# A change to a kernel

A Trainium2 kernel in raw Bass. Each change is traced through the code before it is run; then its result is given, and at the end why.

## The inputs

From the reference program:

~~~python
D_MODEL = 2048
BATCH = 1
SEQ = 256
DEPTH = 1
Q_BLOCK = 128
SWA_HEADS = 8
SWA_KV_HEADS = 2
SWA_HEAD_DIM = 64
SWA_WINDOW = 128
SB_HEADS = 4
SB_HEAD_DIM = 128
NSA_HEADS = 8
NSA_KV_HEADS = 2
NSA_HEAD_DIM = 64
CMP_BLOCK = 32
CMP_STRIDE = 16
CMP_HIDDEN = 256
SEL_BLOCK = 64
SEL_TOPK = 8
NSA_WINDOW = 512
D_FF = -(-8 * D_MODEL // (3 * 256)) * 256
NEG = -1e30
SEL_FORCE = 1e9
RMS_EPS = 1e-6
IN_SPLITS = (
    SWA_HEADS * SWA_HEAD_DIM, SWA_KV_HEADS * SWA_HEAD_DIM, SWA_KV_HEADS * SWA_HEAD_DIM,
    SB_HEADS * SB_HEAD_DIM, SB_HEADS * SB_HEAD_DIM, SB_HEADS * SB_HEAD_DIM,
    NSA_HEADS * NSA_HEAD_DIM,
    NSA_KV_HEADS * NSA_HEAD_DIM, NSA_KV_HEADS * NSA_HEAD_DIM,
    NSA_KV_HEADS * NSA_HEAD_DIM, NSA_KV_HEADS * NSA_HEAD_DIM,
    NSA_KV_HEADS * NSA_HEAD_DIM, NSA_KV_HEADS * NSA_HEAD_DIM,
    3 * NSA_HEADS,
    3 * D_MODEL,
)
N_IN = sum(IN_SPLITS)
kernel_name = "hybrid_swa_stickbreak_nsa_block"
_drawn_inputs = setup_inputs
def setup_inputs(seed: int = 0) -> dict:
    key = jax.random.key(seed)
    ks = jax.random.split(key, 20)
    f32 = jnp.float32
    def nrm(k, shape, fan_in):
        return jax.random.normal(k, shape, f32) * (fan_in ** -0.5)
    def gain(k, shape):
        return 1.0 + 0.02 * jax.random.normal(k, shape, f32)
    cmp_in = CMP_BLOCK * NSA_HEAD_DIM
    w_a = SWA_HEADS * SWA_HEAD_DIM
    w_b = SB_HEADS * SB_HEAD_DIM
    w_c = NSA_HEADS * NSA_HEAD_DIM
    return {
        "x": jax.random.normal(ks[0], (BATCH, SEQ, D_MODEL), f32),
        "norm_mix": gain(ks[1], (DEPTH, D_MODEL)),
        "w_in": nrm(ks[2], (DEPTH, D_MODEL, N_IN), D_MODEL),
        "swa_sinks": 0.5 * jax.random.normal(ks[3], (DEPTH, SWA_HEADS), f32),
        "cmp_pe_k": 0.1 * jax.random.normal(ks[4], (DEPTH, CMP_BLOCK, NSA_HEAD_DIM), f32),
        "cmp_w1_k": nrm(ks[5], (DEPTH, cmp_in, CMP_HIDDEN), cmp_in),
        "cmp_w2_k": nrm(ks[6], (DEPTH, CMP_HIDDEN, NSA_HEAD_DIM), CMP_HIDDEN),
        "cmp_pe_v": 0.1 * jax.random.normal(ks[7], (DEPTH, CMP_BLOCK, NSA_HEAD_DIM), f32),
        "cmp_w1_v": nrm(ks[8], (DEPTH, cmp_in, CMP_HIDDEN), cmp_in),
        "cmp_w2_v": nrm(ks[9], (DEPTH, CMP_HIDDEN, NSA_HEAD_DIM), CMP_HIDDEN),
        "w_branch_swa": nrm(ks[10], (DEPTH, w_a, D_MODEL), w_a),
        "w_branch_sb": nrm(ks[11], (DEPTH, w_b, D_MODEL), w_b),
        "w_branch_nsa": nrm(ks[12], (DEPTH, w_c, D_MODEL), w_c),
        "w_out": nrm(ks[13], (DEPTH, D_MODEL, D_MODEL), D_MODEL),
        "norm_ffn": gain(ks[14], (DEPTH, D_MODEL)),
        "w_gate": nrm(ks[15], (DEPTH, D_MODEL, D_FF), D_MODEL),
        "w_up": nrm(ks[16], (DEPTH, D_MODEL, D_FF), D_MODEL),
        "w_down": nrm(ks[17], (DEPTH, D_FF, D_MODEL), D_FF),
        "norm_final": gain(ks[18], (D_MODEL,)),
    }
def setup_inputs(seed=0):
    import zlib
    import numpy as np
    out = dict(_drawn_inputs(seed))
    spreads = {}
    factors = {'norm_mix': 4.566,
     'swa_sinks': 21.219,
     'cmp_pe_k': 8.0,
     'cmp_pe_v': 2.958,
     'norm_ffn': 4.038,
     'norm_final': 8.078}
    for name, (base, spread) in spreads.items():
        noise = np.random.default_rng([zlib.crc32(name.encode()), seed]).standard_normal(out[name].shape)
        drawn = base * np.exp(spread * noise) if base else spread * noise
        out[name] = jnp.asarray(drawn.astype(out[name].dtype))
    for name, factor in factors.items():
        out[name] = (out[name] * factor).astype(out[name].dtype)
    return out
~~~

## The kernel

This version passes the check below. Parts that the changes do not touch are left out, as marked.

~~~python
from contextlib import ExitStack
import concourse.bass as bass
from concourse import mybir
F32 = mybir.dt.float32
F32R = mybir.dt.float32r
ALU = mybir.AluOpType
ACT = mybir.ActivationFunctionType
AX_X = mybir.AxisListType.X
P = 128
TT = 2
S = TT * P
D = 2048
KD = D // P
W = 512
NC_D = D // W
FF = 5632
KF = FF // P
NC_F = FF // W
HD = 64
HEADS = 8
PAIRS = HEADS // 2
SB_HEADS = 4
N_CMP = 15
NP_CMP = 16
MLP_W = 256
EPS = 1e-6
NEG = -1.0e35
SCALE = 0.125
SB_SCALE = float(128) ** -0.5
QA, KA, VA = 0, 512, 640
QB, KB, VB = 768, 1280, 1792
QC, KCMP, VCMP, KSEL, VSEL, KWIN, VWIN = 2304, 2816, 2944, 3072, 3200, 3328, 3456
GC, NGC = 3584, 24
GATES = 3608
N_PROJ = GATES
WQ = 480
UK = 2
RING = 4
UPC = KD // UK
N_QKV = -(-N_PROJ // WQ)
U_MIX = N_QKV * UPC
U_OUT = U_MIX + 12 * UPC + 12 * 2
U_FFN = U_OUT + NC_D * UPC
LAG = 3
Q4 = W // 2
HALVES = ((0, 6), (6, NC_F))
KH = 4 * max(b - a for a, b in HALVES)
SEVEN = (0, 1, 2, 4, 5, 7)
# ... lines 49 to 55 stand in the diff
MOVING, STATIONARY = 128, 192
X_PIECES = [(0, W // 2), (W // 2, W)] + [(_c * W, (_c + 1) * W) for _c in range(1, NC_D)]
GATE_COL = [GATES + 2 * D, GATES, GATES + D]
def mix_plan():
    plan, u = [], U_MIX
    for g in range(12):
        plan.append(("gate", g, u))
        u += UPC
        if g >= 5:
            plan.append(("branch", g - 5, u))
            u += 2
    for b in range(7, 12):
        plan.append(("branch", b, u))
        u += 2
    assert u == U_OUT
    return plan
MIX = mix_plan()
CHUNKS = [("qkv", c, c * UPC, UPC) for c in range(N_QKV)]
CHUNKS += [(k, i, u, {"gate": UPC, "branch": 2}[k]) for k, i, u in MIX]
CHUNKS += [("out", c, U_OUT + c * UPC, UPC) for c in range(NC_D)]
Q_FFN = len(CHUNKS)
def ffn_plan():
    plan = []
    for h, (a, b) in enumerate(HALVES):
        for i in range(a, b):
            g, up = ([(what, i, j) for j in range(UPC)] for what in ("gate", "up"))
            plan += g[0:5] if i == a else [last[4], g[0], g[1], g[2], last[5], last[6], last[7], g[3], g[4]]
            plan += [up[0], g[5], g[6], up[1], g[7], up[2], up[3]]
            last = up
        d = [[("down", (h, c), j) for j in range(2 * (b - a))] for c in range(NC_D)]
        plan += [d[0][0], last[4], d[0][1], last[5], d[0][2], last[6], last[7]] + d[0][3:] + d[1] + d[2] + d[3]
    return plan
FFN = ffn_plan()
U_END = U_FFN + len(FFN)
AT = {entry: U_FFN + n for n, entry in enumerate(FFN)}
GATE_END = {AT["gate", i, UPC - 1]: i for i in range(NC_F)}
GATE_END_0 = AT["gate", 0, UPC - 1]
UP_END = {AT["up", i, UPC - 1]: i for i in range(NC_F)}
ACT_T_AT = {AT[("down", (h, 0), 5) if i == b - 1 else ("gate", i + 1, 5)]: i
            for h, (a, b) in enumerate(HALVES) for i in range(a, b)}
ACT_LO_AT = {v if i + 1 in (b for _, b in HALVES) else v + LAG: i for v, i in ACT_T_AT.items()}
KD_H = [2 * (b - a) for a, b in HALVES]
DOWN_END = {AT["down", (h, c), KD_H[h] - 1]: (h, c) for h in range(2) for c in range(NC_D)}
LAST_DOWN = (1, NC_D - 1)
LAST_BANK = 6
CHUNK_OF = {}
for _q, (_k, _i, _u, _n) in enumerate(CHUNKS):
    for _j in range(_n):
        CHUNK_OF[_u + _j] = (_q, _j)
def gate_by_sevens(q):
    return q < Q_FFN and CHUNKS[q][0] == "gate" and CHUNKS[q][1] in GATES_BY_SEVENS
def by_sevens(h, c):
    return c in DOWN_COLS[h]
def folded(h, c):
    return sum((g, b) <= (h, c) for g in range(2) for b in DOWN_COLS[g])
def is_seven(u):
    if U_MIX <= u < U_OUT:
        q, j = CHUNK_OF[u]
        return gate_by_sevens(q) and j in GATE_SEVEN
    if not U_FFN <= u < U_END:
        return False
    what, i, j = FFN[u - U_FFN]
    if what == "down":
        return by_sevens(*i) and j in DOWN_SEVEN[i[0]]
    return what == "up" and j in SEVEN
SEVENS = [u for u in range(U_MIX, U_END) if is_seven(u)]
N_SEVEN = {u: n for n, u in enumerate(SEVENS)}
# ... lines 123 to 129 stand in the diff
    return next(h for h, (a, b) in enumerate(HALVES) if a <= i < b)
MLP_AT = [4, 6]
MLP_PIECE = 4
N_PIECE = KD // MLP_PIECE
BRANCH_END = {i: u + 1 for k, i, u in MIX if k == "branch"}
CMP = 8
N_SOFT = 13
def soft(i):
    if i < CMP:
        return ("sel", "win")[i % 2], i // 2
    return ("cmp", None) if i == CMP else ("swa", i - CMP - 1)
def soft_slot(i):
    return 9 + 3 * i if i <= CMP else 12 + 3 * i
SOFT_AT = {soft_slot(i): i for i in range(N_SOFT)}
PROBS_T_AT = {soft_slot(i) + 5: i for i in range(N_SOFT)}
VALUES_AT = {soft_slot(i) + 6: i for i in range(N_SOFT)}
PREP = [(0, "c", KCMP, 0), (1, "c", VCMP, 1), (2, "q", QC, 0), (3, "q", QC, 1), (4, "k", KSEL, 0), (5, "k", KWIN, 1),
        (34, "q", QA, 0), (35, "q", QA, 1), (36, "k", KA, 0),
        (50, "sq", QB, 0), (51, "sq", QB, 1), (52, "sk", KB, 0), (53, "sk", KB, 1)]
PREP_AT = {p[0]: n for n, p in enumerate(PREP)}
NSA_GATES_SLOT = 3
DVE_OUT = [(NC_D - 1, 0), (0, NC_D - 1)]
ACT_OUT = [(1, 2), (1, 2)]
def stick_slot(h, step):
    return 76 + 6 * h + step
STICK = {}
for _h in range(SB_HEADS):
    for _s in (0, 5, 9):
        STICK.setdefault(stick_slot(_h, _s), []).append((_h, _s))
def merge_T_at(m):
    return BRANCH_END[2 * NC_D + m] + LAG
def out_T_at(m):
    return U_OUT + (m + 1) * UPC - 1 + LAG
def evac_engine(q):
    return "act" if CHUNKS[q][0] == "gate" and not gate_by_sevens(q) else "dve"
def gates_folded(q):
    return sum(gate_by_sevens(p) for p in range(q + 1))
def evac_count(q):
    return sum(evac_engine(r) == evac_engine(q) for r in range(q + 1))
def width(u):
    return min(WQ, N_PROJ - u // UPC * WQ) if u < U_MIX else W
def landed(u):
    units = range(u % RING, u + 1, RING)
    twice = [v for v in units if v in CHUNK_OF and CHUNKS[CHUNK_OF[v][0]][0] == "branch"
             and CHUNKS[CHUNK_OF[v][0]][1] < 2 * NC_D]
    return 16 * (len(units) + len(twice))
def slope(h):
    return 2.0 ** -(h + 1)
def head(pr, a):
    return pr + PAIRS * a
def build_layer(nc, x_in, norm_mix, w_in, sinks, pe_k, w1_k, w2_k, pe_v, w1_v, w2_v,
                w_br_a, w_br_b, w_br_c, w_out, norm_ffn, w_gate, w_up, w_down, norm_final, out):
    ctx = ExitStack()
    with ctx:
        top = [nc.sbuf_base + (MOVING - nc.sbuf_base) % LINE]
        def at(name, shape, offset, dt=F32):
            return nc.alloc_sbuf_tensor_at(name, [P] + shape, dt, offset=offset)
        def place(name, shape, dt=F32):
            n = 4
            for s in shape:
                n *= s
            n = (n + 31) // 32 * 32
# ... lines 192 to 204 left out
        X = place("x", [TT, D])
# ... lines 206 to 268 left out
        second = proj_at + tile + (STATIONARY - proj_at - tile) % LINE
        hS_at = (proj_at, second, proj_at + c_cols)
        assert GATE_SEVEN is None or len(GATE_SEVEN) <= 3
        hS = [at("h_sums_%d" % n, [2, 4, P], hS_at[n], F32R) for n in range(len(GATE_SEVEN))]
        h_total = [at("h_sums_%d_whole" % n, [4, P], hS_at[n] + 16 * P) for n in range(len(GATE_SEVEN))]
        gate_t_sum = at("gate_weight_sums", [3, Q4], proj_at + 32 * P)
        h_both = at("h_two_blocks", [2, S], second + 32 * P)
        gate_u_two = at("gate_sum_1_6", [Q4], proj_at + c_cols + 32 * P)
        last_at = proj_at + tile + c_cols
        last_at += (MOVING - last_at) % LINE
        gate_ext_lo = at("gate_weight_sums_lo", [3, Q4], last_at, F32R)
        assert last_at + 12 * Q4 <= proj_at + 2 * tile
        ext_at = mid + 8 * KD * S + (MOVING - STATIONARY) % LINE
        ext_hi = at("weight_sums_hi", [2, 3, Q4], ext_at, F32R)
        ext_lo = at("weight_sums_lo", [2, 3, Q4], ext_at + 2 * 3 * 4 * Q4, F32R)
        assert ext_at + 4 * 3 * 4 * Q4 <= nc.sbuf_top
        h_sb = at("h2_two_blocks", [2, 2, P], low + 8 * KD * S)
        h_sum = at("h2_sums", [2, 4, P], low + 8 * KD * S + 4 * 4 * P)
        gfin = at("norm_final", [D], mid)
        def sum_buffer(u):
            return t_sum if u >= U_FFN else gate_t_sum
        def ext_buffer(u):
            e = N_SEVEN[u] % 2
            return ext_hi[:, e, :, :], gate_ext_lo[:, :, :] if u < U_FFN and e == 1 else ext_lo[:, e, :, :]
        xs = X[:, :, :].rearrange("p t d -> p (t d)")
        qT = xs[:, 0:1024].rearrange("p (r s) -> p r s", r=PAIRS)
        q_rows = xs[:, 2048:3072].rearrange("p (t r a d) -> p t r a d", t=TT, r=PAIRS, a=2)
        kT = [xs[:, 1024 + S * n:1024 + S * (n + 1)] for n in range(2)]
        blkT = xs[:, 3072:4096].rearrange("p (k m c) -> p k m c", k=KD, m=2)
        sqT = xs[:, 2048:3072].rearrange("p (h s) -> p h s", h=SB_HEADS)
        skT = xs[:, 3072:4096].rearrange("p (h s) -> p h s", h=SB_HEADS)
        rows = sig[:, 0, 0, :].rearrange("p (a c) -> p a c", a=4)
        yacc = merged[:, 0, 0:PAIRS * S].rearrange("p (r s) -> p r s", r=PAIRS)
        w1 = [t.rearrange("p (k c) -> p k c", k=KD)
              for t in (merged[:, :, :].rearrange("p t d -> p (t d)"),
                        sig[:, 2:6, :, :].rearrange("p g t w -> p (g t w)"))]
        s_z = sc[:, 0, 1, :]
        s_ln = sc[:, 1, 0, :]
        s_sp = sc[:, 1, 1, :]
        s_arg = pT[:, 0, 0, :]
        s_surv = pT[:, 0, 1, :]
        s_w = pT[:, 1, 0, :]
        bank = [ctx.enter_context(nc.psum_tensor(f"bank{i}", [P, W], F32)) for i in range(8)]
        def sem(name):
            return ctx.enter_context(nc.semaphore(name))
        raw_ready = [sem(f"raw_ready{i}") for i in range(RING)]
        hi_ready = sem("hi_ready")
        first_hi_ready = sem("first_hi_ready")
        lo_ready = sem("lo_ready")
        unit_used = sem("unit_used")
        emptied = {"act": sem("emptied_by_act"), "dve": sem("emptied_by_dve")}
        x_ready = [sem(f"x_ready{i}") for i in range(len(X_PIECES))]
        norm_row_ready = sem("norm_row_ready")
        rows_ready = sem("rows_ready")
        ident_ready = sem("ident_ready")
        gains_full = sem("gains_full")
        gains_ready = sem("gains_ready")
        t_full = sem("transposes_full")
        t_hi = sem("transposed_hi")
        t_lo = sem("transposed_lo")
        squares = sem("squares")
        mean_ready = sem("mean_ready")
        root_ready = sem("root_ready")
        rstd_ready = sem("rstd_ready")
        x_again = sem("x_again")
        consts_ready = sem("consts_ready")
        zeros_ready = sem("zeros_ready")
        w2_ready = sem("w2_ready")
        sinks_ready = sem("sinks_ready")
        prep_full = sem("prep_full")
        prep_done = sem("prep_done")
        q_rows_ready = sem("q_rows_ready")
        nsa_gates = sem("nsa_gates_ready")
        w1_ready = [sem("w1_k_ready"), sem("w1_v_ready")]
        fold_ready = sem("fold_ready")
        sums_full = sem("mlp_sums_full")
        sums_read = sem("mlp_sums_read")
        hidT_full = sem("hiddenT_full")
        hidT_ready = sem("hiddenT_ready")
        mlp_down = sem("mlp_down")
        cmp_ready = sem("compressed_ready")
        scores_full = sem("scores_full")
        scores_sb = sem("scores_masked")
        exps = sem("exps")
        probs = sem("probs")
        probsT_full = sem("probsT_full")
        probsT = sem("probsT")
        values_full = sem("values_full")
        values_read = sem("values_read")
        z_full = sem("stick_z_full")
        z_ready = sem("stick_z_ready")
        z_ln = sem("stick_ln")
        z_sp = sem("stick_softplus")
        z_spm = sem("stick_softplus_masked")
        z_cum = sem("stick_cum_full")
        z_arg = sem("stick_arg")
        z_surv = sem("stick_surv")
        z_w = sem("stick_weights")
        z_val = sem("stick_values_full")
        h_copied = sem("h2_blocks_copied")
        h_summed = sem("h2_summed")
        h_sum_hi = sem("h2_sums_hi_ready")
        h_sum_lo = sem("h2_sums_ready")
        w_summed = sem("weights_summed")
        ext_hi_ready = sem("weight_sums_hi_ready")
        ext_ready = sem("weight_sums_ready")
        hT_summed = sem("hT_summed")
        hT_sum_hi = sem("hT_sums_hi_ready")
        hT_sum_lo = sem("hT_sums_ready")
        gate_copied = sem("gate_products_copied")
        gate_folded = sem("gate_products_folded")
        a_summed = sem("act_summed")
        a_sum_hi = sem("act_sums_hi_ready")
        a_sum_lo = sem("act_sums_ready")
        down_copied = sem("down_products_copied")
        down_folded = sem("down_products_folded")
        silu_ready = sem("silu_ready")
        p_copied = sem("products_copied")
        up_emptied = sem("up_banks_emptied")
        act_full = sem("act_rows_ready")
        aT_full = sem("actT_full")
        aT_hi = sem("actT_hi_ready")
        added = sem("result_added")
        tile0_full = sem("token_tile0_full")
        tile1_half_full = sem("token_tile1_half_full")
        aT_lo = sem("actT_ready")
        gfin_ready = sem("gfin_ready")
        gained = sem("gained")
        scaled = {"dve": sem("scaled_by_dve"), "act": sem("scaled_by_act")}
# ... lines 398 to 411 left out
        x_b = x_in.rearrange("(t p) d -> p t d", p=P)
# ... lines 413 to 418 left out
        def _(sp):
# ... lines 420 to 450 left out
            def xload(n):
                cols = slice(X_PIECES[n][0], X_PIECES[n][1])
                sp.dma_start(X[:, :, cols], x_b[:, :, cols]).then_inc(x_ready[n], 16)
# ... lines 454 to 472 left out
            for u in range(U_FFN, U_END):
                what, i, j = FFN[u - U_FFN]
                free(u - RING + 1)
                if what == "down":
# ... lines 477 to 480 left out
            for t in range(TT):
                for n in range(NC_D // 2):
                    for name, c in (("dve", DVE_OUT[t][n]), ("act", ACT_OUT[t][n])):
                        if (t, n, name) == (TT - 1, NC_D // 2 - 1, "act"):
                            continue
                        sp.wait_ge(scaled[name], t * NC_D // 2 + n + 1)
                        sp.dma_start(out_b[:, t, c * W:(c + 1) * W], X[:, t, c * W:(c + 1) * W]).then_inc(stored, 16)
            sp.wait_ge(stored, 16 * TT * NC_D)
        @block.gpsimd
        def _(pool):
            def select(t, pattern, base, cm, op, fill):
                return pool.affine_select(out=t, in_=t, compare_op=op, fill=fill, base=base,
                                          pattern=pattern, channel_multiplier=cm)
            link(pool, "pool", pool.memset(ident[:, :], 0.0))
            select(ident[:, :], [[-1, P]], 0, 1, ALU.not_equal, 1.0).then_inc(ident_ready, 1)
            pool.iota(negdist[:, 0:P], pattern=[[1, P]], base=0, channel_multiplier=-1,
                      allow_small_or_imprecise_dtypes=True)
            pool.iota(negdist[:, P:3 * P], pattern=[[1, S]], base=-P, channel_multiplier=-1,
                      allow_small_or_imprecise_dtypes=True)
            link(pool, "pool", pool.iota(nd_c[:, :, :], pattern=[[-P, TT], [NP_CMP, NP_CMP]], base=31,
                                         channel_multiplier=-1, allow_small_or_imprecise_dtypes=True))
            select(nd_c[:, :, :], [[P, TT], [-NP_CMP, NP_CMP]], -31, 1, ALU.is_ge, NEG)
            select(negdist[:, 0:P], [[-1, P]], 0, 1, ALU.is_ge, NEG)
            link(pool, "pool", select(negdist[:, P:3 * P], [[-1, S]], P, 1, ALU.is_ge, NEG))
            pool.tensor_copy(negdist_w[:, 0:P], negdist[:, 0:P])
            pool.affine_select(out=negdist_w[:, P:3 * P], in_=negdist[:, P:3 * P], compare_op=ALU.is_ge, fill=NEG,
                               base=-1, pattern=[[1, S]], channel_multiplier=-1)
            for h in range(HEADS):
                pool.tensor_scalar(bias_c[:, :, h, :], nd_c[:, :, :], slope(head(h // 2, h % 2)), None, ALU.mult)
            pool.memset(valid_c[:, :, :], 1.0)
            pool.memset(strict[:, :], 1.0)
            pool.memset(later[:, :], 1.0)
            pool.memset(ones[:, :], 1.0)
            pool.memset(kcz[:, :, :], 0.0)
            link(pool, "pool", pool.memset(head_mask[:, :], 1.0))
            select(valid_c[:, :, :], [[P, TT], [-NP_CMP, NP_CMP]], -31, 1, ALU.is_ge, 0.0)
            select(strict[:, 0:P], [[1, P]], 0, -1, ALU.is_gt, 0.0)
            select(strict[:, 2 * P:3 * P], [[1, P]], 0, -1, ALU.is_gt, 0.0)
            select(later[:, :], [[-1, P]], 0, 1, ALU.is_gt, 0.0)
            link(pool, "pool", select(head_mask[:, :], [[-NP_CMP, HEADS]], 0, 1, ALU.is_ge, 0.0))
            select(head_mask[:, :], [[NP_CMP, HEADS]], NP_CMP - 1, -1, ALU.is_ge, 0.0).then_inc(consts_ready, 1)
            for a, src in enumerate((norm_ffn.rearrange("(k p) -> k p", p=P), pe_k.rearrange("(k a) d -> k (a d)", a=2),
                                     pe_v.rearrange("(k a) d -> k (a d)", a=2))):
                pool.dma_start(rows[0:KD, 1 + a, :], src).then_inc(rows_ready, 16)
            w2k_src = w2_k.rearrange("(k p) d -> p k d", p=P)
            pool.dma_start(w2k[:, :, 0, :], w2k_src).then_inc(w2_ready, 16)
            pool.dma_start(w2k[:, :, 1, :], w2k_src).then_inc(w2_ready, 16)
            pool.dma_start(w2v[:, :, :], w2_v.rearrange("(k p) d -> p k d", p=P)).then_inc(w2_ready, 16)
            pool.dma_start(sinkb[:, :], sinks.partition_broadcast(P)).then_inc(sinks_ready, 16)
            pool.wait_ge(t_lo, UPC)
            pool.wait_ge(squares, 2 * NC_D)
            pool.memset(xs[:, 3072:4096], 0.0).then_inc(zeros_ready, 1)
            for n, w in enumerate((w1_k, w1_v)):
                for a in range(N_PIECE):
                    ks = slice(MLP_PIECE * a, MLP_PIECE * (a + 1))
                    pool.wait_ge(unit_used, UPC + 6 * (N_PIECE * n + a))
                    pool.dma_start(w1[n][:, ks, :], blocks(w)[:, ks, :]).then_inc(w1_ready[n], 16)
            for n, col in enumerate((QC, QA)):
                pool.wait_ge(emptied["dve"], -(-KCMP // WQ)) if n == 0 else pool.wait_ge(prep_done, 4)
                for t in range(TT):
                    heads = proj[:, t, col:col + HEADS * HD].rearrange("p (a r d) -> p r a d", a=2, r=PAIRS)
                    last = pool.tensor_copy(q_rows[:, t, :, :, :], heads)
                last.then_inc(q_rows_ready, 1)
            for h in range(SB_HEADS):
                pool.wait_ge(z_sp, h + 1)
                pool.tensor_tensor(s_sp, s_sp, strict[:, :], ALU.mult).then_inc(z_spm, 1)
                pool.wait_ge(z_surv, h + 1)
# ... lines 548 to 555 stand in the diff
            pool.wait_ge(unit_used, AT["down", LAST_DOWN, 0] + 1)
            for n in range(NC_D - 1):
                pool.wait_ge(squares, 2 * TT * NC_D + TT * (n + 1))
                for t in range(TT):
                    last = pool.tensor_tensor(X[:, t, n * W:(n + 1) * W], X[:, t, n * W:(n + 1) * W],
                                              gfin[:, n * W:(n + 1) * W], ALU.mult)
                last.then_inc(gained, 1)
        @block.tensor
        def _(pe):
            def transpose(dst, src, n=P):
                return pe.transpose(dst, src, ident[0:n, 0:n])
            def products(slot, lhs, pair, first, last, k0, width=W, tiles=tuple(range(TT)), halves=(0, 1), apart=False):
                l_hi, l_lo = lhs
                parts = [(h * Q4, (h + 1) * Q4) for h in halves] if width == W else [(0, width)]
                for k, t, (a, b) in [(k, t, part) for k in range(UK) for t in tiles for part in parts]:
                    moved = apart and t == TT - 1 and a > 0
                    dst = bank[LAST_BANK][:, 0:Q4] if moved else bank[2 * pair + t][:, a:b]
                    x_hi, x_lo = (m[:, k0 + k, t * P:(t + 1) * P] for m in (l_hi, l_lo))
                    w_hi, w_lo = (m[:, slot, k, a:b] for m in (whi, wlo))
                    opening = first and k == 0 and (a == 0 or moved)
                    pe.matmul(dst, x_hi, w_hi, start=opening, stop=False, skip_group_check=True)
                    pe.matmul(dst, x_hi, w_lo, start=False, stop=False, skip_group_check=True)
                    m = pe.matmul(dst, x_lo, w_hi, start=False, stop=last and k == UK - 1, skip_group_check=True)
                return m
            def unit(u, lhs, q, j, n, width=W):
                pe.wait_ge(lo_ready, u + 1)
                m = products(u % RING, lhs, q % 2, j == 0, j == n - 1, UK * j, width)
                m.then_inc(unit_used, 1)
            def pair_free(q):
                if q >= 2:
                    pe.wait_ge(emptied[evac_engine(q - 2)], evac_count(q - 2))
            opened = set()
            def into(i, b, q, lhs, rhs, stop):
                l_hi, l_lo = lhs
                r_hi, r_lo = rhs
                dst = bank[b][:, q * Q4:(q + 1) * Q4]
                pe.matmul(dst, l_hi, r_hi, start=(i, b) not in opened, stop=False, skip_group_check=True)
                opened.add((i, b))
                pe.matmul(dst, l_hi, r_lo, start=False, stop=False, skip_group_check=True)
                return pe.matmul(dst, l_lo, r_hi, start=False, stop=stop, skip_group_check=True)
            def quarters(u, k, c):
                return tuple(m[:, u % RING, k, c * Q4:(c + 1) * Q4] for m in (whi, wlo))
            def block_unit(u, key, lhs, k0, sums, two, three, stop, six=6):
                def block(k, t):
                    return tuple(m[:, k0 + k, t * P:(t + 1) * P] for m in lhs)
                if not is_seven(u):
                    for k in range(UK):
                        into(key, three, 0, block(k, 0), quarters(u, k, 0), stop)
                        into(key, two, 0, block(k, 0), quarters(u, k, 1), stop)
                        into(key, two, 1, block(k, 1), quarters(u, k, 0), stop)
                        m = into(key, three, 1, block(k, 1), quarters(u, k, 1), stop)
                    return m
                def total(r):
                    return tuple(m[:, r, :] for m in sums)
                def extra(r):
                    return tuple(m[:, r, :] for m in ext_buffer(u))
                into(key, six, 0, block(0, 0), quarters(u, 0, 0), True)
                into(key, three, 0, block(1, 0), quarters(u, 1, 0), stop)
                into(key, two, 0, total(3), quarters(u, 1, 1), stop)
                into(key, six, 1, total(1), quarters(u, 0, 1), True)
                pe.wait_ge(ext_ready, N_SEVEN[u] + 1)
                into(key, six + 1, 0, total(0), extra(0), True)
                into(key, six + 1, 1, total(2), extra(1), True)
                return into(key, two, 1, block(1, 1), extra(2), stop)
            def gate_unit(u, lhs, q, j):
# ... lines 621 to 630 left out
                block_unit(u, ("gate", q), lhs, UK * j, sums, pair, pair + 1, j == UPC - 1, six=other).then_inc(unit_used, 1)
            def straight(u):
# ... lines 633 to 640 left out
                if kind == "branch":
                    s = i // NC_D
                    pe.wait_ge(values_read, (CMP + 1, N_SOFT, N_SOFT + SB_HEADS)[s])
# ... lines 644 to 665 left out
            def mixer_step(k):
# ... lines 667 to 702 left out
                for n, at_slot in enumerate(MLP_AT):
# ... lines 704 to 807 left out
            def follow(u):
                mixer_step(u - U_MIX)
                for m in range(NC_D):
                    if u == merge_T_at(m):
                        pe.wait_ge(emptied["dve"], evac_count(branch_q[2 * NC_D + m]))
                        for g in range(2):
# ... lines 814 to 816 left out
                            else:
                                pe.wait_ge(z_ready, SB_HEADS)
                            transposes_of_rows(n, 4 + g, merged[:, :, (4 * m + 2 * g) * P:(4 * m + 2 * g + 2) * P])
                    if u == out_T_at(m):
                        pe.wait_ge(emptied["dve"], evac_count(out_q[m]))
                        for g in range(2):
# ... lines 823 to 826 left out
                            transposes_of_rows(n, 4 + g, X[:, :, (4 * m + 2 * g) * P:(4 * m + 2 * g + 2) * P])
# ... lines 828 to 846 left out
            def down_unit(u, h, c, j):
                sums = None
                if is_seven(u):
                    n = DOWN_SEVEN[h].index(j)
# ... lines 851 to 856 left out
                return block_unit(u, ("down", h, c), (actT_hi, actT_lo), UK * j, sums, pair, pair + 1, j == KD_H[h] - 1)
            def ffn_unit(u):
                what, i, j = FFN[u - U_FFN]
                if what == "gate":
# ... lines 861 to 869 left out
                    products(u % RING, (h2T_hi, h2T_lo), 0, j == 0, j == UPC - 1, UK * j).then_inc(unit_used, 1)
                elif what == "up":
# ... lines 872 to 879 left out
                    up_unit(u, i, j).then_inc(unit_used, 1)
                else:
# ... lines 882 to 896 left out
                    if by_sevens(h, c):
                        down_unit(u, h, c, j).then_inc(unit_used, 1)
                        return
                    products(u % RING, (actT_hi, actT_lo), c % 2, j == 0, j == n - 1, UK * j,
                             apart=i == LAST_DOWN).then_inc(unit_used, 1)
            def last_units():
                n = KD_H[1]
                def finishing(t, halves):
                    for j in range(n - RING, n):
                        u = AT["down", LAST_DOWN, j]
# ... lines 907 to 910 left out
                        if t == TT - 1 and 1 in halves:
                            m.then_inc(unit_used, 1)
# ... lines 913 to 921 left out
            def x_transposes(m):
# ... lines 923 to 925 left out
                transposes_of_rows(m, 4 + m % 4, X[:, :, 2 * m * P:(2 * m + 2) * P])
# ... lines 927 to 937 left out
            for u in range(UPC):
                if u == 0:
# ... lines 940 to 947 left out
                    first_pass(hT_hi, wlo, False).then_inc(unit_used, 1)
# ... lines 949 to 958 left out
            with pe.Fori(0, (N_QKV - 2) // 2) as i:
                for c in range(2):
# ... lines 961 to 963 left out
                    for j in range(UPC):
                        u0 = UPC * q0 + j
                        pe.wait_ge(lo_ready, i * (2 * UPC) + (u0 + 1))
                        products(u0 % RING, (hT_hi, hT_lo), q0 % 2, j == 0, j == UPC - 1,
                                 UK * j, WQ).then_inc(unit_used, 1)
# ... lines 969 to 979 left out
        def _(act):
            def split(u):
                s = u % RING
                if u >= RING:
                    act.wait_ge(unit_used, u - RING + 1)
# ... lines 985 to 990 left out
                if is_seven(u):
                    n = N_SEVEN[u]
                    if n >= 2:
                        act.wait_ge(unit_used, SEVENS[n - 2] + 1)
                    act.activation(ext_buffer(u)[0], sum_buffer(u)[:, :, :], ACT.Copy).then_inc(ext_hi_ready, 1)
            def split_in_loop(u0, rounds, units, cols=W):
                s = u0 % RING
                act.wait_ge(raw_ready[s], rounds * 16 + landed(u0))
                act.wait_ge(unit_used, units + (u0 - RING + 1))
# ... lines 1000 to 1009 left out
            def square(t, c, junk, done):
                if done:
                    act.wait_ge(squares, done)
                act.activation(junk[:, :], X[:, t, c * W:(c + 1) * W], ACT.Square,
# ... lines 1014 to 1017 left out
            def gate_silu(v, i):
                act.wait_ge(unit_used, v + 1)
# ... lines 1020 to 1026 left out
            def copy_products(v, i):
                act.wait_ge(unit_used, v + 1)
# ... lines 1029 to 1033 left out
            def copy_gate_products(v, q):
                i = CHUNKS[q][1]
                act.wait_ge(unit_used, v + 1)
# ... lines 1037 to 1040 left out
            def copy_down_products(v, h, c):
                act.wait_ge(unit_used, v + 1)
                if c == DOWN_COLS[h][0]:
                    act.wait_ge(a_sum_lo, act_sums(h, len(DOWN_SEVEN[h])))
# ... lines 1045 to 1067 left out
            def follow(v):
# ... lines 1069 to 1084 left out
                if j == n - 1 and kind == "gate" and not gate_by_sevens(q):
                    act.wait_ge(unit_used, v + 1)
# ... lines 1087 to 1099 left out
                if v - 1 in ACT_SUM_AT:
                    hi_of_act_sums(*ACT_SUM_AT[v - 1])
# ... lines 1102 to 1126 left out
            def mixer_step(k):
# ... lines 1128 to 1132 left out
                for n, at_slot in enumerate(MLP_AT):
# ... lines 1134 to 1220 left out
            def scale_piece(t, n):
                act.wait_ge(gained, n + 1)
                piece = X[:, t, n * W:(n + 1) * W]
# ... lines 1224 to 1230 left out
            for h, total in enumerate((sumsq[:, 1, c:c + 1], sumsq_end[:, :])):
                act.wait_ge(added, TT * (NC_D + c) + 2 + h)
                act.wait_ge(squares, 2 * TT * NC_D + TT * c + 1 + h)
                act.activation(bank[7][:, 0:Q4], X[:, 1, c * W + h * Q4:c * W + (h + 1) * Q4], ACT.Square,
# ... lines 1235 to 1241 left out
            act.dma_start(out_b[:, 1, n * W:(n + 1) * W], X[:, 1, n * W:(n + 1) * W]).then_inc(stored, 16)
        @block.vector
        def _(dve):
# ... lines 1245 to 1287 left out
            def up_rows(v, i):
                dve.wait_ge(unit_used, v + 1)
# ... lines 1290 to 1320 left out
            def fold_gate(v, q):
                seven = bank[2 * (1 - q % 2) + 1][:, :].rearrange("p (q c) -> p q c", q=2)
                quarter = gate_quarters(q)
                dve.wait_ge(unit_used, v + 1)
# ... lines 1325 to 1329 left out
            def finish_gate(v, q):
                quarter = gate_quarters(q)
                two, three = (bank[2 * (q % 2) + b][:, :].rearrange("p (q c) -> p q c", q=2) for b in range(2))
                dve.wait_ge(unit_used, v + 1)
# ... lines 1334 to 1336 left out
            def sums_of_act(h, n):
                k0 = UK * DOWN_SEVEN[h][n]
# ... lines 1339 to 1353 left out
            def quarter_pairs(c):
                blocks = X[:, :, :].rearrange("p t d -> p (t d)").rearrange("p (b n) -> p b n", n=Q4)
                q = 2 * NC_D
                return blocks[:, 2 * c + 1:2 * c + q + 1:q - 1, :], blocks[:, 2 * c:2 * c + q + 2:q + 1, :]
            def fold_down(v, h, c):
                seven = bank[7][:, :].rearrange("p (q c) -> p q c", q=2)
                inner, outer = quarter_pairs(c)
                dve.wait_ge(unit_used, v + 1)
# ... lines 1362 to 1373 left out
            def add_down(v, h, c):
                cols = slice(c * W, (c + 1) * W)
                if (h, c) == LAST_DOWN:
                    dve.wait_ge(tile0_full, 1)
                    dve.tensor_tensor(X[:, 0, cols], bank[2 * (c % 2)][:, :], X[:, 0, cols], ALU.add).then_inc(added, 1)
                    norm(3, 3 * TT * NC_D - TT + 1, slice(0, 1))
                    scale_out(0)
                    for half, src in enumerate((bank[2 * (c % 2) + 1], bank[LAST_BANK])):
                        if half == 0:
                            dve.wait_ge(tile1_half_full, 1)
                        else:
                            dve.wait_ge(unit_used, v + 1)
                        piece = X[:, 1, c * W + half * Q4:c * W + (half + 1) * Q4]
# ... lines 1387 to 1396 left out
                if by_sevens(h, c):
                    dve.wait_ge(unit_used, v + 1)
# ... lines 1399 to 1403 left out
                for t in range(TT):
                    dve.wait_ge(unit_used, v + 1)
                    dve.tensor_tensor(X[:, t, cols], bank[2 * (c % 2) + t][:, :], X[:, t, cols], ALU.add).then_inc(added, 1)
            def scale_out(t):
                dve.wait_ge(rstd_ready, 3 + t)
                dve.wait_ge(gfin_ready, 16)
                for n in DVE_OUT[t]:
                    piece = X[:, t, n * W:(n + 1) * W]
# ... lines 1412 to 1415 left out
                        dve.wait_ge(gained, n + 1)
                        last = dve.tensor_scalar(piece, piece, rstd[:, t:t + 1], None, ALU.mult)
                    last.then_inc(scaled["dve"], 1)
            def lo_of_transposed(n, b, lo, hi, gain):
                dve.wait_ge(t_hi, n + 1)
                src = bank[b][:, :].rearrange("p (k s) -> p k s", k=UK)
                if gain is None:
                    dve.tensor_tensor(lo, src, hi.bitcast(F32), ALU.subtract).then_inc(t_lo, 1)
                else:
                    for k in range(UK):
                        last = dve.scalar_tensor_tensor(lo[:, k, :], src[:, k, :], gain[:, k:k + 1],
                                                        hi[:, k, :].bitcast(F32), ALU.mult, ALU.subtract)
                    last.then_inc(t_lo, 1)
            def norm(n, done, tiles=slice(0, TT)):
                dve.wait_ge(squares, done)
                total, mean = (stat[:, r, tiles] for r in (2, 0))
                chain(dve.tensor_reduce(out=total, in_=sumsq[:, tiles, :], axis=AX_X, op=ALU.add))
                dve.tensor_scalar(mean, total, 1.0 / D, EPS, ALU.mult, ALU.add).then_inc(mean_ready, 1)
                inverse_root(n, tiles)
            def inverse_root(n, tiles):
                root, y, z = (stat[:, r, tiles] for r in (1, 3, 4))
                dve.wait_ge(root_ready, n)
                chain(dve.reciprocal(y, root))
                for t in range(tiles.start, tiles.stop):
                    y_t = stat[:, 3, t:t + 1]
                    last = dve.scalar_tensor_tensor(stat[:, 4, t:t + 1], y_t, stat[:, 0, t:t + 1], y_t, ALU.mult, ALU.mult)
                chain(last)
                chain(dve.tensor_scalar(z, z, -0.5, 1.5, ALU.mult, ALU.add))
                dve.tensor_tensor(rstd[:, tiles], y, z, ALU.mult).then_inc(rstd_ready, 1)
            def split_y(r, k, src):
                chain(dve.tensor_copy(yT_hi[:, r, k, :], src))
                return dve.tensor_tensor(yT_lo[:, r, k, :], src, yT_hi[:, r, k, :].bitcast(F32), ALU.subtract)
            def empty_projection(pair, cols, w=WQ):
                for t in range(TT):
                    last = dve.tensor_scalar(proj[:, t, cols], bank[2 * pair + t][:, 0:w], rstd[:, t:t + 1], None, ALU.mult)
                last.then_inc(emptied["dve"], 1)
            def follow(v):
                q, j = CHUNK_OF.get(v, (0, 0))
                kind, i, _, n = CHUNKS[q]
                pair = q % 2
                if j == n - 1 and kind == "qkv":
                    dve.wait_ge(unit_used, v + 1)
                    empty_projection(pair, slice(i * WQ, min((i + 1) * WQ, N_PROJ)), width(v))
                if v in GATE_SUM_AT:
                    sums_of_hT(GATE_SUM_AT[v])
                if v - 1 in GATE_SUM_AT:
                    lo_of_hT_sums(GATE_SUM_AT[v - 1])
                if v in GATE_MID:
                    fold_gate(v, GATE_MID[v])
                if j == n - 1 and gate_by_sevens(q):
                    finish_gate(v, q)
                if j == n - 1 and kind == "branch":
                    s, c = i // NC_D, i % NC_D
                    dve.wait_ge(unit_used, v + 1)
                    dve.wait_ge(emptied["act"], i + 1)
                    cols = slice(c * W, (c + 1) * W)
                    for t in range(TT):
                        dst = merged[:, t, cols] if s == 0 else sig[:, i % SIG, t, :]
                        last = dve.tensor_tensor(dst, bank[2 * pair + t][:, :], sig[:, i % SIG, t, :], ALU.mult)
                    if s > 0:
                        chain(last)
                        last = dve.tensor_tensor(merged[:, :, cols], merged[:, :, cols], sig[:, i % SIG, :, :], ALU.add)
# ... lines 1478 to 1484 stand in the diff
                    last.then_inc(emptied["dve"], 1)
                if v in UP_END:
                    up_rows(v, UP_END[v])
                if v in ACT_LO_AT:
                    lo_of_act(ACT_LO_AT[v])
                if v in ACT_SUM_AT:
                    sums_of_act(*ACT_SUM_AT[v])
                if v - 1 in ACT_SUM_AT:
                    lo_of_act_sums(*ACT_SUM_AT[v - 1])
                if v in DOWN_MID:
                    fold_down(v, *DOWN_MID[v])
                if v in DOWN_END:
                    add_down(v, *DOWN_END[v])
                mixer_step(v - U_MIX)
                for m in range(NC_D):
                    for g in range(2):
                        k0 = 4 * m + 2 * g
                        if v == merge_T_at(m):
                            lo_of_transposed(UPC + 2 * m + g, 4 + g, hT_lo[:, k0:k0 + 2, :], hT_hi[:, k0:k0 + 2, :], None)
                        if v == out_T_at(m):
                            lo_of_transposed(2 * UPC + 2 * m + g, 4 + g, h2T_lo[:, k0:k0 + 2, :],
                                             h2T_hi[:, k0:k0 + 2, :], gainT[:, 1, k0:k0 + 2])
                            if 2 * m + g in SEVEN:
                                sums_of_h2(m, g)
                        if v == out_T_at(m) + 1 and 2 * m + g in SEVEN:
                            lo_of_sums(SEVEN.index(2 * m + g), g)
            def prepare(p):
                _, what, col, b = PREP[p]
                dve.wait_ge(prep_full, p + 1)
                src = bank[4 + b][:, :].rearrange("p (a s) -> p a s", a=2)
                if what == "q":
                    last = dve.tensor_scalar(qT[:, 2 * b:2 * b + 2, :], src, SCALE, None, ALU.mult)
                elif what == "sq":
                    last = dve.tensor_copy(sqT[:, 2 * b:2 * b + 2, :], src)
                elif what == "sk":
                    last = dve.tensor_copy(skT[:, 2 * b:2 * b + 2, :], src)
                elif what == "k":
                    last = dve.tensor_copy(kT[1 if col == KWIN else 0], src[:, 0, :])
                else:
                    m = 0 if col == KCMP else 1
                    for a in range(2):
                        half = slice(HD * a, HD * (a + 1))
                        for g in range(2):
                            tok = src[half, 0, g * P:(g + 1) * P].rearrange("p (n s) -> p s n", s=8)
                            for e in range(2):
                                ks = slice(8 * e, 8 * e + 8)
                                last = dve.tensor_tensor(
                                    blkT[half, ks, m, NP_CMP * g:NP_CMP * g + N_CMP], tok[:, :, e:e + N_CMP],
                                    gainT[half, 2 + m, ks].unsqueeze(2).to_broadcast([HD, 8, N_CMP]), ALU.add)
                last.then_inc(prep_done, 1)
            def quadrant_sum():
                dve.wait_ge(ident_ready, 1)
                dve.tensor_reduce(out=fold[:, :], in_=ident[:, :].rearrange("p (q c) -> p c q", q=4), axis=AX_X,
                                  op=ALU.add).then_inc(fold_ready, 1)
            def masked_scores(i):
                kind, pr = soft(i)
                dve.wait_ge(scores_full, i + 1)
                if i >= 2:
                    dve.wait_ge(probsT_full, i - 1)
                if kind == "cmp":
                    s = sc[:, i % 2, 0, 0:S].rearrange("p (q h n) -> p q h n", q=TT, h=HEADS)
# ... lines 1546 to 1615 left out
            def mixer_step(k):
# ... lines 1617 to 1622 left out
                for n, at_slot in enumerate(MLP_AT):
# ... lines 1624 to 1639 left out
                for h, s in STICK.get(k, []):
# ... lines 1641 to 1650 left out
                    if s == 9:
                        dve.wait_ge(z_val, h + 1)
                        if h == 0:
                            dve.wait_ge(unit_used, BRANCH_END[NC_D - 1] + 1)
# ... lines 1655 to 1678 left out
            with dve.Fori(0, (N_QKV - 2) // 2) as i:
                for c in range(2):
                    for j in range(UPC):
                        u0 = UPC + c * UPC + j
                        split_unit(u0 % RING, i * (2 * UPC) + (u0 + 1), WQ)
                        if j == LAG - 1:
                            dve.wait_ge(unit_used, i * (2 * UPC) + UPC * (1 + c))
# ... lines 1686 to 1721 left out
~~~

## The check

Each version is built for the chip and then run in the instruction-level simulator with its race detector on. The run must end, and the outputs must be finite and agree with the reference within bounds. A version can fail by a data race, a semaphore race, a deadlock, NaN or inf, wrong values, a read of memory that it has not written, or a refusal by the build. The simulator fills memory that was never written with NaN and refuses most reads of bytes that still belong to an earlier tile. The race detector takes semaphore waits and drains, with what follows from them, as order. Queue order serves between TensorE's matmuls and transposes, except in the row-tile case below; on another engine it does not order a compute instruction's write after an earlier compute instruction's read, whatever the distance. It also counts as data races, when nothing orders them, two engines on one PSUM bank and 32-partition quadrant, reads included; two matmuls from different row tiles of one tiling mode into one bank and quadrant; and two Pool instructions in which different Q7 cores both read or both write the same 16 partitions, the cores being counted from each operand's start partition. A wait on an engine's compute instruction covers its earlier compute instructions. Most reads of SBUF or PSUM bytes last written under another tensor's name are refused, padding included.

## Change 1, to the kernel above

~~~diff
--- before.py
+++ after.py
@@ -49,7 +49,7 @@
 GATE_SEVEN = (3, 5)
 GATES_BY_SEVENS = (7, 8, 9, 10, 11)
 GATE_SUMS_SLOT = 56
-DOWN_SEVEN = ((1, 4, 6, 9), (1, 4, 7))
+DOWN_SEVEN = ((1, 4, 6, 9), (2, 5, 7))
 DOWN_COLS = ((1, 2, 3), (1, 2))
 SIG = 6
 LINE = 512
@@ -123,7 +123,8 @@
 GATE_MID = {u + GATE_SEVEN[-1]: q for q, (_, _, u, _) in enumerate(CHUNKS) if gate_by_sevens(q)}
 GATE_SUM_AT = {U_MIX + GATE_SUMS_SLOT + 3 * n: n for n in range(len(GATE_SEVEN))}
 DOWN_MID = {AT["down", (h, c), DOWN_SEVEN[h][-1]]: (h, c) for h in range(2) for c in DOWN_COLS[h]}
-ACT_SUM_AT = {AT["down", (h, 0), 3 + 2 * n]: (h, n) for h in range(2) for n in range(len(DOWN_SEVEN[h]))}
+ACT_SUM_AT = {AT["down", (0, 0), 3 + 2 * n]: (0, n) for n in range(4)}
+ACT_SUM_AT.update({AT["down", (1, c), j]: (1, n) for n, (c, j) in enumerate([(0, 4), (0, 7), (1, 1)])})
 def act_sums(h, n):
     return h * len(DOWN_SEVEN[0]) + n
 def half_of(i):
@@ -548,8 +549,9 @@
                 if h >= 1:
                     pool.wait_ge(z_val, h)
                 pool.tensor_tensor(s_w, s_surv, strict[:, :], ALU.mult).then_inc(z_w, 1)
-                if h == SB_HEADS - 1:
-                    pool.dma_start(X[:, :, :], x_b).then_inc(x_again, 16)
+            for c in range(NC_D):
+                pool.wait_ge(unit_used, U_OUT - UPC + 3 * c)
+                pool.dma_start(X[:, :, c * W:(c + 1) * W], x_b[:, :, c * W:(c + 1) * W]).then_inc(x_again, 16)
             pool.wait_ge(unit_used, AT["up", NC_F - 1, UPC - 1] + 1)
             pool.dma_start(gfin[:, :], norm_final.partition_broadcast(P)).then_inc(gfin_ready, 16)
             pool.wait_ge(gfin_ready, 16)
@@ -1478,7 +1480,7 @@
                     last.then_inc(emptied["dve"], 1)
                 if j == n - 1 and kind == "out":
                     dve.wait_ge(unit_used, v + 1)
-                    dve.wait_ge(x_again, 16)
+                    dve.wait_ge(x_again, 16 * (i + 1))
                     for t in range(TT):
                         last = dve.tensor_tensor(X[:, t, i * W:(i + 1) * W], bank[2 * pair + t][:, :],
                                                  X[:, t, i * W:(i + 1) * W], ALU.add)
~~~

### Trace

1. Hunks in order.
 - `DOWN_SEVEN[1]` goes from (1,4,7) to (2,5,7). It feeds `is_seven`, `SEVENS`, `N_SEVEN`, `DOWN_MID`, and the blocks read by `sums_of_act`.
 - `ACT_SUM_AT`: half 0 keeps units 3,5,7,9 of column 0. Half 1 moves from (1,0) units 3,5,7 to (1,0) units 4,7 and (1,1) unit 1.
 - Pool: one DMA of all of `X` under `x_again` becomes four column DMAs, each behind a `unit_used` wait, all on `x_again`.
 - DVE: the "out" wait becomes `16 * (i + 1)`.

2. Numbers. `N_QKV` = ceil(3608/480) = 8, so `U_MIX` = 64 and `U_OUT` = 64 + 96 + 24 = 184. `KD_H` = [12, 10].

3. Are the activation blocks ready for the new sums? A chunk supplies two units, so units 2, 5 and 7 of half 1 belong to chunks 7, 8 and 9. Chunk 9's low part is done at `("gate", 10, 5)` plus 3 units, before `("down", (1,0), 4)`. Only chunk 10 (units 8, 9) arrives at (1,0) unit 5, and no sum reads it. This closes through `ACT_LO_AT`.

4. Can the late third sum hang PE? DVE sums at v = (1,1) unit 1 and makes the low part at unit 2 via `v - 1 in ACT_SUM_AT`. The consumer is (1,1) unit 7. Followers trail by `LAG` = 3, so DVE reaches that step around the split of unit 5, and the ring of 4 needs only unit 1 freed there. The first consumer, (1,1) unit 2, needs sum 0, made at (1,0) units 4 and 5. ACT's `a_sum_lo` wait asks for 4 + 3 = 7 at `DOWN_MID`, (1,1) unit 7, which is later still. No cycle appears in the printed order.

5. Do the counts and accumulation flags still fit? `act_sums(1,n)` = 4 + n, and the dictionary's positions rise in that order. For (1,1), units 0 and 1 are now plain, and `into` opens `two` and `three` by `opened`. Unit 2 opens `six` and `six + 1`. The last seven is still unit 7, so the fold position is unchanged and finishing unit 9 still closes. The extension slots keep `SEVENS[n - 2] + 1` as their reuse wait. The scratch buffers inside `sums_of_act` and the waits in `down_unit` are left out; nothing printed conflicts.

6. X reload, old readers: could a column DMA overwrite `qT`, `sqT` or `skT` while PE still needs them? The DMAs follow the stick loop on Pool, including `z_surv` at 4 and `z_val` at 3, and now also wait for `unit_used` 176 or more. That is no earlier than the old single DMA, which stood right after the last `s_w` product. The columns are disjoint, so the add into chunk 0 does not touch columns still being loaded.

7. Is there a deadlock through the new waits? The thresholds are 184 - 8 + 3c = 176, 179, 182, 185. DVE's first need is x_again 16 after `unit_used` 192. Unit 185 does not need any output chunk emptied. This closes.

8. The semaphore itself: what does `x_again >= 16` prove? Between DMAs Pool executes only `pool.wait_ge(unit_used, U_OUT - UPC + 3 * c)`; no wait on `x_again` stands in the loop. The `unit_used` increments come from PE matmuls and say nothing of DMA 0. All four DMAs can be issued by `unit_used` 185, while DVE's first wait comes only after 192. So up to four DMAs are in flight on one semaphore.

9. Does the Pool queue order their completions? The Trainium skill's page "DMA: Bandwidth & Descriptors" says that a DMA's 16 increments come from engines finishing independently, that two DMAs in flight sharing a semaphore can let the earlier wait pass before the earlier DMA has landed, and that one semaphore per in-flight slot is needed. So 16 can be reached with part of DMA 1's increments, or all of them, in place of DMA 0's. The waits for 32 and 48 have the same flaw. Only 64 covers a complete set.

10. Does any line close it? `X_PIECES` loads get a semaphore each in `x_ready`, but here one is shared. Before the change, one DMA and one threshold of 16 had no ambiguity. DVE's own waits come after all issues, so they cannot order the increments. The adds on columns 0, 1 and 2 consequently also lack a proven order after their loads.

11. Weighing: the half-1 rescheduling closes on the printed lines. The intermediate `x_again` waits can be met by different increments, a fault visible on any schedule to a detector that checks ordering; the unordered X add is its consequence. The forecast is a semaphore race at `dve.wait_ge(x_again, 16 * (i + 1))`, with i = 0 met first.

Verdict before the run: it fails with a semaphore race (chance of passing: 10 in 100).

### Result

The version failed with a semaphore race.

~~~text
SemaphoreRace: DVE (I-16041) waits for semaphore $127 x_again >= 16, which can be met by Pool (I-1255) (incremented it to 16) and also by Pool (I-1261) (incremented it to 64): on hardware the wait may pass after either.
~~~

## Trying a fix

Steps 8 and 9 found it: the DVE wait is `x_again >= 16`, while Pool's I-1255 and I-1261, the first and fourth column DMAs, reach 16 and 64 unordered. Pool must wait for each completed column before issuing the next; this needs no further semaphore.

~~~diff
--- before.py
+++ after.py
@@ -552,4 +552,6 @@
             for c in range(NC_D):
                 pool.wait_ge(unit_used, U_OUT - UPC + 3 * c)
+                if c >= 1:
+                    pool.wait_ge(x_again, 16 * c)
                 pool.dma_start(X[:, :, c * W:(c + 1) * W], x_b[:, :, c * W:(c + 1) * W]).then_inc(x_again, 16)
             pool.wait_ge(unit_used, AT["up", NC_F - 1, UPC - 1] + 1)
~~~

Each later DMA is issued only after all increments counted by `16 * c` have arrived, so its own increments are ordered after those that the matching DVE wait counts. Thresholds 16, 32 and 48 then stand for whole columns, and 64 for all four. The new Pool waits depend only on DMAs already issued, so they add no cycle. The remaining risk is the rescheduled half-1 sums, whose buffers and some waits are left out. Chance of passing: 85 in 100.

The patched version passed the check.

The pass confirms that the Pool wait on `16 * c` closes the race, and it accepts the (2, 5, 7) schedule in the same run; the patched version was not run on a chip. The patch cures the fault, since an earlier column has landed in full before the next DMA is issued. It gives up having several column loads in flight at once and keeps the four staged loads.

## Why change 1 failed

The deciding rule is in the Trainium skill's "DMA: Bandwidth & Descriptors": a DMA's 16 increments arrive independently, so DMAs in flight on one semaphore can fill each other's count. Before the change, a single DMA of the whole `X` was the only incrementer, and 16 was its full count.

A chip could be harmed: that page reports stale data on trn2 from this sharing. Here the add could read old `X` columns, and a late load could overwrite the sum.

The trace in hindsight. Steps 8 and 9 decided it.

Step 10 is false in "DVE's own waits come after all issues". Pool's `unit_used` waits are lower bounds, and nothing printed makes Pool issue all four DMAs before DVE passes `unit_used` 192. The race does not need that claim.

Step 6 goes too far in "the add into chunk 0 does not touch columns still being loaded". Disjoint columns keep that add off columns 1 to 3 only; the wait for 16 can pass while column 0 itself is still being loaded.

Steps 4 and 5 rested partly on left-out lines of `down_unit` and `sums_of_act`. The patched version keeps the (2, 5, 7) schedule, so the check accepts it.

To carry over. When one DMA under a semaphore is cut into several, check whether any waits below the final total are used while more than one piece can be in flight; if so, the increments that such a wait does not count must be ordered after that wait or after the increments that it counts, for instance by a completion wait before the next issue. Otherwise give each piece its own semaphore, or wait only for the final total.
